# A change to a kernel

A Trainium2 kernel in raw Bass. Each change is traced through the code before it is run; then its result is given, and at the end why.

## The inputs

From the reference program:

~~~python
D_MODEL = 1024
BATCH = 1
SEQ = 256
DEPTH = 1
DEC_BATCH = 8
DEC_SEQ = 1
PAST_LEN = 2048
PAGE_SIZE = 128
POOL_WIDTH = D_MODEL // 2
POOL_GROUPS = 4
POOL_GROUP_DIM = POOL_WIDTH // POOL_GROUPS
POOL_WINDOWS = (2, 4, 8, 16)
POOL_HIST = max(POOL_WINDOWS) - 1
MLSTM_WIDTH = D_MODEL - POOL_WIDTH
MLSTM_HEADS = 4
HEAD_DIM = MLSTM_WIDTH // MLSTM_HEADS
CHUNK = 128
MIX_WIDTH = POOL_WIDTH + MLSTM_WIDTH
IN_COLS = POOL_WIDTH + 4 * MLSTM_WIDTH + 2 * MLSTM_HEADS
N_EXPERTS = 32
TOP_K = 4
D_FF = D_MODEL
SWIGLU_ALPHA = 1.702
SWIGLU_LIMIT = 7.0
MOE_BLOCK = 128
PLE_DIM = 256
DN_ALPHA = (2 * DEPTH) ** 0.25
DN_BETA = (8 * DEPTH) ** -0.25
LN_EPS = 1e-5
F32 = jnp.float32
kernel_name = 'hybrid_pool_mlstm_moe_deepnorm_step'
_drawn_inputs = setup_inputs
def setup_inputs(seed: int = 0) -> dict:
    key = jax.random.key(seed)
    ks = jax.random.split(key, 27)
    def nrm(k, shape, s):
        return s * jax.random.normal(k, shape, F32)
    H, dh = MLSTM_HEADS, HEAD_DIM
    return {
        'x_prompt': nrm(ks[0], (BATCH, SEQ, D_MODEL), 1.0),
        'x_sample': nrm(ks[1], (DEC_BATCH, DEC_SEQ, D_MODEL), 1.0),
        'state_pool': nrm(ks[2], (DEPTH, DEC_BATCH, POOL_HIST, POOL_WIDTH), 1.0),
        'state_mlstm_C': nrm(ks[3], (DEPTH, DEC_BATCH, H, dh, dh), 0.1),
        'state_mlstm_n': nrm(ks[4], (DEPTH, DEC_BATCH, H, dh), 0.1),
        'state_mlstm_m': nrm(ks[5], (DEPTH, DEC_BATCH, H), 0.5),
        'p_prompt': nrm(ks[6], (DEPTH, BATCH, SEQ, PLE_DIM), 1.0),
        'p_sample': nrm(ks[7], (DEPTH, DEC_BATCH, DEC_SEQ, PLE_DIM), 1.0),
        'w_in': nrm(ks[8], (DEPTH, D_MODEL, IN_COLS), D_MODEL ** -0.5),
        'b_i': nrm(ks[9], (DEPTH, H), 0.1),
        'b_f': jax.random.uniform(ks[10], (DEPTH, H), F32, 3.0, 6.0),
        'w_pool': nrm(ks[11], (DEPTH, POOL_GROUPS, POOL_GROUP_DIM, POOL_GROUP_DIM), POOL_GROUP_DIM ** -0.5),
        'pool_scale': 1.0 + nrm(ks[12], (DEPTH, POOL_WIDTH), 0.1),
        'mh_g': 1.0 + nrm(ks[13], (DEPTH, MLSTM_WIDTH), 0.1),
        'w_out': nrm(ks[14], (DEPTH, MIX_WIDTH, D_MODEL), DN_BETA * MIX_WIDTH ** -0.5),
        'ln1_g': 1.0 + nrm(ks[15], (DEPTH, D_MODEL), 0.1),
        'ln1_b': nrm(ks[16], (DEPTH, D_MODEL), 0.02),
        'w_router': nrm(ks[17], (DEPTH, D_MODEL, N_EXPERTS), D_MODEL ** -0.5),
        'b_router': nrm(ks[18], (DEPTH, N_EXPERTS), 0.01),
        'w_mlp1': nrm(ks[19], (DEPTH, N_EXPERTS, D_MODEL, 2 * D_FF), D_MODEL ** -0.5),
        'b_mlp1': nrm(ks[20], (DEPTH, N_EXPERTS, 2 * D_FF), 0.02),
        'w_mlp2': nrm(ks[21], (DEPTH, N_EXPERTS, D_FF, D_MODEL), DN_BETA * D_FF ** -0.5),
        'b_mlp2': nrm(ks[22], (DEPTH, N_EXPERTS, D_MODEL), 0.02),
        'ln2_g': 1.0 + nrm(ks[23], (DEPTH, D_MODEL), 0.1),
        'ln2_b': nrm(ks[24], (DEPTH, D_MODEL), 0.02),
        'w_ple': nrm(ks[25], (DEPTH, PLE_DIM, D_MODEL), DN_BETA * PLE_DIM ** -0.5),
        'w_ple_gate': nrm(ks[26], (DEPTH, D_MODEL, D_MODEL), D_MODEL ** -0.5),
    }
def setup_inputs(seed=0):
    import zlib
    import numpy as np
    out = dict(_drawn_inputs(seed))
    spreads = {}
    factors = {'b_router': 3.347, 'b_mlp1': 8.0, 'b_mlp2': 6.29, 'ln2_b': 2.974}
    for name, (base, spread) in spreads.items():
        noise = np.random.default_rng([zlib.crc32(name.encode()), seed]).standard_normal(out[name].shape)
        drawn = base * np.exp(spread * noise) if base else spread * noise
        out[name] = __import__('jax').numpy.asarray(drawn.astype(out[name].dtype))
    for name, factor in factors.items():
        out[name] = (out[name] * factor).astype(out[name].dtype)
    return out
~~~

## The kernel

This version passes the check below. Parts that the changes do not touch are left out, as marked.

~~~python
from contextlib import ExitStack
import numpy as np
import concourse.bass as bass
from concourse import mybir
F32 = mybir.dt.float32
BF16 = mybir.dt.bfloat16
I32 = mybir.dt.int32
U32 = mybir.dt.uint32
ALU = mybir.AluOpType
ACT = mybir.ActivationFunctionType
AX = mybir.AxisListType
P = 128
D = 1024
KD = D // P
SEQ = 256
SAMPLES = 8
TOK = SEQ + SAMPLES
CHUNKS = [(0, P), (P, P), (SEQ, SAMPLES)]
# ... lines 19 to 24 left out
EXPERTS = 32
# ... lines 26 to 28 left out
BLOCK = 64
PASSES = -(-TOK // BLOCK)
STEP = 4
TABLE = PASSES * EXPERTS + 2 * STEP
GTABLE = TABLE + 1
FAR = 16384.0
ALPHA = 2.0 ** 0.25
# ... lines 36 to 47 left out
C_ID, C_CAUSAL, C_BEFORE, C_ONES, C_SLOT = 0, 128, 256, 384, 512
# ... lines 49 to 58 left out
C_END = C_PLACE + TABLE
# ... lines 60 to 81 left out
def build(nc, consts, x_prompt, x_sample, state_pool, state_C, state_n, state_m, p_prompt, p_sample,
# ... lines 83 to 86 left out
    with ExitStack() as ctx:
        def sb(name, shape, dt=F32):
            return ctx.enter_context(nc.sbuf_tensor(name, shape, dt))
        sems = {}
        def sem(name):
            if name not in sems:
                sems[name] = ctx.enter_context(nc.semaphore(name))
            return sems[name]
        ctx.enter_context(nc.allow_non_contiguous_dma(reason="gate columns and small states"))
        ring = sb("ring", [P, SLOTS, SLOT])
        cst = sb("cst", [P, C_END])
# ... lines 98 to 109 left out
        ln1_row = pool_side[:, 0:D]
# ... lines 111 to 119 left out
        bank = [ctx.enter_context(nc.psum_tensor(f"bank{b}", [P, 512], F32)) for b in range(8)]
# ... lines 121 to 128 left out
        TURNED = {0: ((bank[6], 0), (bank[7], 0)), 2: ((bank[1], 256),), 1: ((bank[6], 0), (bank[7], 0))}
        ident = cst[:, C_ID:C_ID + P]
        ones = cst[:, C_ONES:C_ONES + P]
        eps = cst[:, C_EPS:C_EPS + 1]
        xtok = xreg[:, 0:3 * D].rearrange("p (c d) -> p c d", c=3)
# ... lines 134 to 164 left out
        before16 = sb("before16", [P, P], BF16)[:, :]
        ones16 = sb("ones16", [P, P], BF16)[:, :]
        mask = sb("mask", [P, 3, EXPERTS], BF16)[:, :, :]
# ... lines 168 to 172 left out
        s_bn = stat[0:STATES, 16:22]
        s_mv = stat[0:STATES, 22:24]
        h_bn = sb("h_bn", [P, HEADS, 6])
# ... lines 176 to 182 stand in the diff
        ln1_cols = small[:, 142:158].rearrange("p (s k) -> p s k", s=2)
        ln1_shift = [stat[:, 58 + c:59 + c] for c in range(3)]
        sdiag = scol[0:STATES, 3, :]
        scq = sb("scq", [P, STATES])[:, :]
        ln1_rows_of_pairs = sb("ln1_rows_of_pairs", [P, 2, KD])[:, :, :]
        s_spread = small[0:2 * HEADS, 54:86]
        ukeep = sb("ukeep", [P, 4, HIST + SAMPLES])
        SMALL_OUTS = 8
# ... lines 191 to 215 left out
        pos_table = part(3 * TABLE).rearrange("p (c n) -> p c n", c=3)
        gate_table = part(3 * GTABLE).rearrange("p (c n) -> p c n", c=3)
        assert off[0] <= T_O * TOK
        onehot = part(3 * BLOCK).rearrange("p (c s) -> p c s", c=3)
        places = part(3 * 2 * EXPERTS).rearrange("p (c r e) -> p c r e", c=3, r=2)
        xgT = part(512).rearrange("p (q h s) -> p q h s", q=4, h=2)
# ... lines 222 to 229 left out
        early_wple = moe[:, glu_at + 512:glu_at + 512 + 2 * D].rearrange("p (k n) -> p k n", k=2)
        assert glu_at + 512 + 2 * D <= TILES * TOK
        early_p = hist_mix[:, 512:1024].rearrange("p (i k) -> p i k", i=2)
        early_pT = moe[:, glu_at:glu_at + 2 * (P + SAMPLES)].rearrange("p (k n) -> p k n", k=2)
        mix_flat = mixT[:, :, :].rearrange("p k n -> p (k n)")
        eout = mix_flat[:, 0:512]
        hotT = mix_flat[:, 512:512 + 2 * TOK].rearrange("p (b t) -> p b t", b=2)
        combine_in = mix_flat[:, 0:512 + 2 * TOK]
        embedded_rows = mix_flat[:, 1088:1088 + D]
        embedded_samples = hist_mix[:, 768:1024]
# ... lines 240 to 247 left out
        place_parts = sb("place_parts", [2 * EXPERTS, TOK], BF16)[:, :]
        far_row = place_parts[0:1, 0:3 * EXPERTS]
# ... lines 250 to 252 left out
        x1T = xT
# ... lines 254 to 277 left out
        def gate_out(c):
            return ring[:, 10 + c, 0:D]
# ... lines 280 to 285 stand in the diff
                      1: (bank[5][:, :], bank[0][:, 0:256], bank[2][:, 0:256])}
        PIECES = {0: (slice(0, 512), slice(512, 1024)), 1: (slice(0, 512), slice(512, 768), slice(768, 1024))}
# ... lines 288 to 292 left out
        before = [2 if s < 4 else 1 if s < 10 else 0 for s in range(SLOTS)]
        @block.sync
        def _(sp):
            for c in (0, 1, 2):
                t0, n = CHUNKS[c]
                src = x_prompt[0, t0:t0 + n, :] if c < 2 else x_sample[:, 0, :]
                sp.dma_start(xtok[0:n, c, :], src).then_inc(sem(f"x_in{c}"), 16)
# ... lines 300 to 311 left out
            sp.dma_start(cst[:, C_ID + P:C_END], consts[:, C_ID + P:C_END]).then_inc(sem("cst_in"), 16)
# ... lines 313 to 371 left out
            for c in range(2):
                sp.dma_start(xtok[:, c, :], x_prompt[0, c * P:(c + 1) * P, :]).then_inc(sem("x_again"), 16)
            sp.wait_ge(sem("rest_cleared"), 1)
            sp.dma_start(xtok[0:SAMPLES, 2, :], x_sample[:, 0, :]).then_inc(sem("x_again"), 16)
# ... lines 376 to 389 left out
            sp.dma_start(early_wple, w_ple[0].rearrange("(k p) n -> p k n", p=P)).then_inc(sem("ple_in"), 16)
            sp.wait_ge(sem("mix_ps"), 3)
# ... lines 392 to 394 left out
            sp.wait_ge(sem("mix_ps"), 5)
# ... lines 396 to 419 left out
            npass = sp.value_load(extra[0:1, 0:1], min_val=0, max_val=PASSES - 1) + 1
# ... lines 421 to 432 left out
            sp.dma_start(ring[:, 4, :].rearrange("p (k n) -> p k n", k=2),
                         w_ple[0].rearrange("(k p) n -> p k n", p=P)).then_inc(sem("ple_in"), 16)
# ... lines 435 to 455 left out
            sp.wait_ge(sem("small_out"), 16 * SMALL_OUTS)
        @block.tensor
        def _(pe):
# ... lines 459 to 553 left out
            def sample_rows(i):
# ... lines 555 to 559 left out
                pe.transpose(bank[6][0:STATES, i * HD:(i + 1) * HD], scol[:, i, :], ident).then_inc(sem("srow_ps"), 1)
# ... lines 561 to 616 left out
              .then_inc(sem("wsum_ps"), 1)
            project(19)
            pe.wait_ge(sem("terms_done"), 1)
# ... lines 620 to 625 stand in the diff
                    for k in ks:
                        w = ring[:, k // 2, :].rearrange("p (k n) -> p k n", k=2)
                        last = pe.matmul(banks[half][0:n, :], mixT[:, k, t0:t0 + n],
                                         w[:, k % 2, half * 512:half * 512 + 512], start=(k == 0), stop=(k == KD - 1))
                    if ks[-1] == KD - 1:
                        last.then_inc(sem("mix_ps"), 1)
            def turn_rows(c, half, ready):
                n = CHUNKS[c][1]
                pe.wait_ge(sem("rows_summed"), ready)
                b, at = TURNED[c][half]
                for k in range(4 if c < 2 else KD):
                    kk = 4 * half + k
                    width = n if c == 2 else P
                    last = pe.transpose(b[:, at + k * width:at + k * width + n],
                                        xtok[0:n, c, kk * P:(kk + 1) * P], ident[0:n, 0:n])
                last.then_inc(sem("x1T_ps"), 1)
            def router(c, done):
                t0, n = CHUNKS[c]
                pe.wait_ge(sem("x1T_done"), done)
                for k in range(KD):
                    q = k % 4
                    last = pe.matmul(logits_bank[c][32 * q:32 * q + EXPERTS, 0:n], wrout[:, k, :], x1T[:, k, t0:t0 + n],
                                     start=(k < 4), stop=(k >= 4))
                last.then_inc(sem("part_ps"), 1)
# ... lines 650 to 658 left out
            first, second = (bank[0], bank[1]), (bank[2], bank[5])
# ... lines 660 to 664 left out
            pe.transpose(bank[7][0:STATES, 0:P], scq, ident).then_inc(sem("scq_ps"), 1)
# ... lines 666 to 673 left out
            pe.transpose(bank[3][0:HEADS, 0:P], CT[:, :, HD], ident).then_inc(sem("cfin_ps"), 1)
# ... lines 675 to 691 left out
            last.then_inc(sem("mix_ps"), 1)
            pe.wait_ge(sem("pT_done"), 1)
            turn_rows(0, 0, 1)
            turn_rows(0, 1, 2)
            mix(1, second, range(4, KD), (0,))
            pe.wait_ge(sem("wsum_ready"), 2)
            router(0, 2)
            turn_rows(2, 0, 3)
# ... lines 700 to 745 stand in the diff
                        last = pe.matmul(bank[2][BLOCK * h:BLOCK * (h + 1), :], where, rows_, start=(c == 0), stop=(c == 2))
                last.then_inc(sem("gathered"), 1)
            def turn_places():
                pe.wait_ge(sem("passes_ready"), 1)
                for c, (t0, n) in enumerate(CHUNKS):
                    last = pe.transpose(bank[3][0:2 * EXPERTS, t0:t0 + n],
                                        places[0:n, c].rearrange("p r e -> p (r e)"), ident[0:n, 0:n])
                last.then_inc(sem("pos_ps"), 1)
# ... lines 754 to 778 left out
                elif u % 2 == 0:
                    missing = 1 if closing and s == slot_of(0) else 0
                    pe.wait_ge(sem(f"slot{s}"), i4 * 12 + 16 * (before[s] + landings(u) - missing))
# ... lines 782 to 788 stand in the diff
                        col = FF * t + 512 * q
                        pe.matmul(bank[q][BLOCK * t:BLOCK * (t + 1), :], sel[:, j % 2, 0:BLOCK],
                                  bias_parts[:, col:col + 512], start=True, stop=False)
                def product(k, rows_, q):
                    for t in range(2):
                        col = FF * t + 512 * q
                        last = pe.matmul(bank[q][BLOCK * t:BLOCK * (t + 1), :], xgT[:, k % 4, k // 4, :],
                                         rows_[:, col:col + 512], start=False, stop=(k == KD - 1))
                    return last
                for k in range(KD):
# ... lines 799 to 804 stand in the diff
                    else:
                        landed(u, i4, closing)
# ... lines 807 to 824 left out
                    elif k == 5:
                        combine(2, (j + 1) % 2)
# ... lines 827 to 833 stand in the diff
                if final_one:
                    for _ in range(2):
                        pe.matmul(bank[2][:, 0:384], ident, xtok[:, 0, 0:384], start=True, stop=True)
# ... lines 837 to 849 left out
                for k in range(8):
# ... lines 851 to 856 left out
                    for h in range(2):
                        last = pe.matmul(bank[4][BLOCK * h:BLOCK * (h + 1), :], aT[:, m, BLOCK * t:BLOCK * (t + 1)],
                                         w[:, k % 2, 512 * h:512 * h + 512], start=False, stop=(k == 7))
# ... lines 860 to 875 stand in the diff
            with pe.Fori(0, npass * EXPERTS - STEP, STEP) as n:
                for j in range(STEP):
                    expert(n + j, j)
            for j in range(STEP):
# ... lines 880 to 886 stand in the diff
            pe.wait_ge(sem("out_done"), npass * EXPERTS + 1)
            done = npass * (3 * EXPERTS)
            pe.wait_ge(sem("comb_read"), done + 1)
            pe.wait_ge(sem("hotT_done"), npass * EXPERTS)
            combine(0, (STEP - 1) % 2, LAST_BANKS[0])
            combine(2, (STEP - 1) % 2, LAST_BANKS[2])
            pe.wait_ge(sem("xg_copied"), npass * EXPERTS)
# ... lines 894 to 898 left out
            def embedding():
                for half in range(2):
# ... lines 901 to 903 left out
                    last.then_inc(sem("ple_ps"), 1)
            def turn_x2(c, before):
                n = CHUNKS[c][1]
                for half in range(2):
# ... lines 908 to 910 left out
                    for k in range(4):
                        kk = 4 * half + k
# ... lines 913 to 925 left out
            pe.wait_ge(sem("ple_in"), 32)
# ... lines 927 to 935 left out
            pe.wait_ge(sem("ple_done"), 5)
# ... lines 937 to 947 left out
        def _(dve):
            counts = {}
            def step(ins, name="dve_chain"):
                counts[name] = counts.get(name, 0) + 1
                ins.then_inc(sem(name), 1)
                dve.wait_ge(sem(name), counts[name])
            TT = dve.tensor_tensor
            TS = dve.tensor_scalar
            STT = dve.scalar_tensor_tensor
# ... lines 957 to 971 left out
            def more(ins, name="dve_chain"):
                counts[name] = counts.get(name, 0) + 1
                ins.then_inc(sem(name), 1)
# ... lines 975 to 1087 left out
            dve.engine_nop().then_inc(sem("vtok_done"), 1)
# ... lines 1089 to 1097 left out
            dve.wait_ge(sem("dve_chain"), counts["dve_chain"])
            dve.engine_nop().then_inc(sem("num_done"), 1)
# ... lines 1100 to 1103 left out
            def head(c, num, dsum):
# ... lines 1105 to 1111 left out
                dve.wait_ge(sem("dve_chain"), counts["dve_chain"])
                for h in range(HEADS):
                    more(dve.bn_aggr(h_mv[:, h, :], h_bn[:, h, :]), "h_mv_ready")
                dve.wait_ge(sem("h_mv_ready"), counts["h_mv_ready"])
# ... lines 1116 to 1131 left out
            dve.memset(xtok[:, 2, 0:D // 2], 0.0).then_inc(sem("rest_cleared"), 1)
# ... lines 1133 to 1138 left out
            dve.wait_ge(sem("dve_chain"), counts["dve_chain"])
# ... lines 1140 to 1143 left out
            dve.wait_ge(sem("dve_chain"), counts["dve_chain"])
            dve.engine_nop().then_inc(sem("num_done"), 1)
# ... lines 1146 to 1150 left out
            dve.wait_ge(sem("dve_chain"), counts["dve_chain"])
# ... lines 1152 to 1166 left out
            for h in range(HEADS):
                ins = STT(mixT[:, 4 + h, SEQ:TOK],
                          bank[7][:, P:P + STATES].rearrange("p (b h) -> p h b", h=HEADS)[:, h, :], mhg[:, h:h + 1],
                          proj[:, T_O + h, SEQ:TOK], ALU.mult, ALU.mult)
# ... lines 1171 to 1181 stand in the diff
                step(dve.reciprocal(row_rstd[c][0:n, :], row_rstd[c][0:n, :]))
                step(TS(ln1_shift[c][0:n, :], row_mv[c][0:n, 0:1], row_rstd[c][0:n, :], -1.0, ALU.mult, ALU.mult),
                     "ln1_scale")
                more(STT(row_term[0:n, c, :], row_terms[0:n, 0:EXPERTS], ln1_shift[c][0:n, :],
                         row_terms[0:n, EXPERTS:2 * EXPERTS], ALU.mult, ALU.add))
            def residual(c, half, b):
# ... lines 1188 to 1193 stand in the diff
                dve.wait_ge(sem("dve_chain"), counts["dve_chain"])
                dve.wait_ge(sem("logits_ps"), i + 1)
                step(STT(logits[0:n, c, :], logits_bank[c][0:n, P:P + EXPERTS], row_rstd[c][0:n, :], row_term[0:n, c, :],
                         ALU.mult, ALU.add))
# ... lines 1198 to 1205 left out
            def peak_of(i):
                c = ORDER[i]
                n = CHUNKS[c][1]
                more(TS(peak[0:n, c:c + 1], top[0:n, c, 0:1], -1.0, None, ALU.mult), "top_ready")
            def gates_of(i):
                c = ORDER[i]
                n = CHUNKS[c][1]
                dve.wait_ge(sem("top_exp"), i + 1)
# ... lines 1214 to 1218 left out
            for half in range(2):
                dve.wait_ge(sem("mix_ps"), half + 1)
# ... lines 1221 to 1229 left out
            moments(2, "row_mv")
            dve.wait_ge(sem("mix_ps"), 4)
            residual(1, 0, bank[2])
# ... lines 1233 to 1274 stand in the diff
                        s = slice(512 * h, 512 * h + 512)
                        ins = STT(total[:, c, s], ins_bank[h][:, :], gate_table[:, c, bass.ds(n, 1)], total[:, c, s],
                                  ALU.mult, ALU.add)
# ... lines 1278 to 1283 left out
            def expert(n, j, final_one=False):
# ... lines 1285 to 1287 left out
                dve.wait_ge(sem("gathered"), n + 1)
# ... lines 1289 to 1295 left out
                for q in range(2):
# ... lines 1297 to 1301 left out
                    TS(glu[:, q, :], hb[:, 0, :], LIMIT, None, ALU.min).then_inc(sem("halves_ready"), 1)
                    TS(lin[:, q, :], hb[:, 1, :], LIMIT, -LIMIT, ALU.min, ALU.max).then_inc(sem("halves_ready"), 1)
                    dve.wait_ge(sem("halves_ready"), n * 4 + 2 * q + 2)
                    STT(lin[:, q, :], lin[:, q, :], 1.0, glu[:, q, :], ALU.add, ALU.mult).then_inc(sem("h_read"), 1)
# ... lines 1306 to 1309 left out
                if not final_one:
                    hot_turned(n + 1, (j + 1) % 2)
                    turned(n + 1)
                dve.wait_ge(sem("comb_read"), n * 3 + 4)
# ... lines 1314 to 1344 stand in the diff
            for i in range(3):
                gates_of(i)
            begin_sum(total[:, 1, :], 1, "total_ready")
            dve.wait_ge(sem("passes_ready"), 1)
            npass = dve.value_load(extra[0:1, 0:1], min_val=0, max_val=PASSES - 1) + 1
# ... lines 1350 to 1356 left out
            def last_sum(c):
# ... lines 1358 to 1362 left out
                dve.engine_nop().then_inc(sem("comb_read"), 1)
# ... lines 1364 to 1380 left out
            def output(c, s, sig, embedded, rows=None):
# ... lines 1382 to 1384 left out
                dve.wait_ge(sem("ple_done"), embedded)
# ... lines 1386 to 1411 left out
        def _(act):
            act.dma_start(ident, consts[:, C_ID:C_ID + P]).then_inc(sem("x_in0"), 16)
# ... lines 1414 to 1430 left out
            act.copy(gate_parts, bank[6][:, 0:TOK]).then_inc(sem("gates_done"), 1)
            act.wait_ge(sem("gates_ps"), 2)
            act.wait_ge(sem("gate_in"), 48)
            act.activation(gates[:, :], bank[6][0:2 * HEADS, 0:TOK], ACT.Identity, bias=gbias).then_inc(sem("gates_done"), 1)
# ... lines 1435 to 1449 left out
            def bias_part(part_):
                r = slice(0, (3 - part_) * EXPERTS)
                act.copy(bias_parts[r, :], bsrc[r, :]).then_inc(sem("bias_cast"), 1)
# ... lines 1453 to 1466 left out
            for src, dst in ((s_gate[:, 0:1], S_DW), (s_col[S_INTER], S_SC)):
                act.activation(s_col[dst], src, ACT.Exp, bias=s_col[S_NM]).then_inc(sem("s_exp_done"), 1)
# ... lines 1469 to 1473 left out
            act.copy(ktok[:, 1], bank[5][:, :].rearrange("p (h d) -> p h d", h=HEADS)).then_inc(sem("ktok_done"), 1)
# ... lines 1475 to 1480 left out
            def root(out_, in_, name):
                act.activation(out_, in_, ACT.Sqrt, bias=eps[0:in_.shape[0], :]).then_inc(sem(name), 1)
# ... lines 1483 to 1489 left out
            act.copy(vtok[:, 1, :, 0:HD], bank[3][:, :].rearrange("p (h d) -> p h d", h=HEADS)).then_inc(sem("vtok_done"), 1)
# ... lines 1491 to 1496 left out
            act.copy(row_terms, bank[7][:, 0:2 * EXPERTS]).then_inc(sem("terms_done"), 1)
            empty_tile(19)
            act.wait_ge(sem("cfin_ps"), 1)
            act.copy(urow[:, :], bank[7][0:HIST + SAMPLES, :]).then_inc(sem("cfin_done"), 1)
# ... lines 1501 to 1506 left out
            act.copy(ncol_out[:, :], bank[3][0:HEADS, 0:P]).then_inc(sem("cfin_done"), 1)
            act.copy(Cfin, bank[4][:, :].rearrange("p (h d) -> p h d", h=HEADS)).then_inc(sem("cfin_done"), 1)
            def ln1_root(i, c):
                n = CHUNKS[c][1]
                act.wait_ge(sem("row_mv"), i + 1)
                root(row_rstd[c][0:n, :], row_mv[c][0:n, 1:2], "row_rstd")
            def ln1_rows(i, c, turned):
                n = CHUNKS[c][1]
                act.wait_ge(sem("ln1_scale"), i + 1)
                act.wait_ge(sem("x1T_ps"), turned)
                for half in range(2):
                    x = xtok[0:n, c, 512 * half:512 * half + 512]
                    act.activation(x, x, ACT.Identity, bias=ln1_shift[c][0:n, :], scale=row_rstd[c][0:n, :])\
                       .then_inc(sem("ln1_ready"), 1)
            def turned_rows(c, half, count):
                t0, n = CHUNKS[c]
                b, at = TURNED[c][half]
                ks, width = (4, P) if c < 2 else (KD, n)
                act.wait_ge(sem("x1T_ps"), count)
# ... lines 1526 to 1531 stand in the diff
                act.copy(LOGIT_PARTS[c], logits_bank[c][:, 0:CHUNKS[c][1]]).then_inc(sem("part_done"), 1)
            def top_exp(i):
                c = ORDER[i]
                n = CHUNKS[c][1]
                act.wait_ge(sem("top_ready"), i + 1)
                act.activation(weight[0:n, c, :], logits[0:n, c, :], ACT.Exp, bias=peak[0:n, c:c + 1])\
                   .then_inc(sem("top_exp"), 1)
            act.wait_ge(sem("pT_ps"), 1)
            act.wait_ge(sem("shT_done"), 1)
            act.copy(early_pT, bank[6][:, :].rearrange("p (k n) -> p k n", k=2)[:, :, 0:P + SAMPLES]).then_inc(sem("pT_done"), 1)
            ln1_root(0, 0)
            act.wait_ge(sem("mix_ps"), 3)
# ... lines 1544 to 1546 left out
            turned_rows(0, 0, 1)
            turned_rows(0, 1, 2)
            ln1_rows(0, 0, 2)
            parts_out(0)
            ln1_root(1, 2)
            turned_rows(2, 0, 3)
# ... lines 1553 to 1562 stand in the diff
            for half in range(2):
                act.dma_start(eout[BLOCK * half:BLOCK * half + 1, :], ln1_b[0:1, 512 * half:512 * half + 512])\
                   .then_inc(sem("ln1_in"), 16)
            def embedded_early(half):
                act.wait_ge(sem("ple_ps"), half + 2)
                act.copy(embedded_rows[:, 512 * half:512 * half + 512], EMBED_BANKS[1][half][:, :]).then_inc(sem("ple_done"), 1)
            embedded_early(0)
            for i in range(3):
                top_exp(i)
            def expert(n, j, final_one=False):
                for q in range(2):
                    act.wait_ge(sem("halves_ready"), n * 4 + 2 * q + 1)
                    act.activation(sig[:, q, :], glu[:, q, :], ACT.Sigmoid, scale=SIG).then_inc(sem("sig_ready"), 1)
                if not final_one:
                    act.wait_ge(sem("gathered"), n + 2)
                    act.copy(hist_mix[:, 0:512], bank[2][:, :]).then_inc(sem("xg_copied"), 1)
                act.wait_ge(sem("aT_ps"), n + 1)
                act.copy(aT, bank[3][:, :].rearrange("p (m s) -> p m s", m=4)).then_inc(sem("aT_done"), 1)
                act.wait_ge(sem("units_used"), n * UNITS + UNITS)
                act.copy(eout, bank[4][:, :]).then_inc(sem("out_done"), 1)
            act.wait_ge(sem("gathered"), 1)
            act.copy(hist_mix[:, 0:512], bank[2][:, :]).then_inc(sem("xg_copied"), 1)
            warm = stat[:, 57:58]
            act.activation(warm, eps, ACT.Sigmoid)
            embedded_early(1)
            act.wait_ge(sem("ple_done"), 3)
            act.nop().then_inc(sem("out_done"), 1)
            act.wait_ge(sem("gates_table"), 2)
            for q in range(1, 4):
                act.copy(gate_table[32 * q:32 * q + SAMPLES, 2, :], gate_table[0:SAMPLES, 2, :])\
# ... lines 1593 to 1598 left out
            act.wait_ge(sem("ple_ps"), 3)
            act.copy(part_high, xtok[0:SAMPLES, 2, :]).then_inc(sem("part_cast"), 1)
# ... lines 1601 to 1604 left out
            act.copy(part_mid, xtok[0:SAMPLES, 2, :]).then_inc(sem("part_cast"), 1)
            act.wait_ge(sem("part_cast"), 2)
            act.copy(sample_parts[32:32 + SAMPLES, :], part_mid).then_inc(sem("sample_moved"), 1)
            act.wait_ge(sem("part_rest"), 2)
            act.copy(sample_parts[0:SAMPLES, :], part_high).then_inc(sem("sample_moved"), 1)
            act.wait_ge(sem("sample_moved"), 11)
            act.wait_ge(sem("passes_ready"), 1)
            npass = act.value_load(extra[0:1, 0:1], min_val=0, max_val=PASSES - 1) + 1
# ... lines 1613 to 1619 left out
            act.copy(pT, P_BANK.rearrange("p (k t) -> p k t", k=2)).then_inc(sem("pT_done"), 1)
            act.activation(warm, eps, ACT.Sqrt)
            def last_root(i, c):
                n = CHUNKS[c][1]
                act.wait_ge(sem("row_mv"), i + 4)
# ... lines 1625 to 1633 left out
            def embedded():
                for half in range(2):
                    act.wait_ge(sem("ple_ps"), 4 + half)
                    act.copy(ring[:, 0, 512 * half:512 * half + 512], EMBED_BANKS[0][half][:, :]).then_inc(sem("ple_done"), 1)
# ... lines 1638 to 1646 left out
            act.wait_ge(sem("comb_read"), npass * (3 * EXPERTS) + 3)
# ... lines 1648 to 1656 left out
            for q in range(4):
                act.copy(ring[0:SAMPLES, 2, 256 * q:256 * q + 256], embedded_samples[32 * q:32 * q + SAMPLES, :])\
                   .then_inc(sem("ple_done"), 1)
# ... lines 1660 to 1666 left out
        def _(pool):
            chain = [0]
            def step(ins):
                chain[0] += 1
                ins.then_inc(sem("pool_chain"), 1)
                pool.wait_ge(sem("pool_chain"), chain[0])
# ... lines 1673 to 1676 left out
            for g, w in enumerate(WINDOWS):
# ... lines 1678 to 1686 left out
                first = window[:, src, 16:32]
# ... lines 1688 to 1698 left out
                pool.engine_nop().then_inc(sem("z_ready"), 1)
# ... lines 1700 to 1707 left out
            pool.engine_nop().then_inc(sem("scq_parts"), 1)
# ... lines 1709 to 1714 left out
            pool.engine_nop().then_inc(sem("wr_ready"), 1)
# ... lines 1716 to 1721 left out
            pool.engine_nop().then_inc(sem("Cnew_done"), 1)
            pool.wait_ge(sem("cfin_done"), 3)
            pool.dma_start(pool_sample[0, :, HIST - 1, :], urow[HIST:HIST + SAMPLES, :]).then_inc(sem("small_out"), 16)
            pool.dma_start(C_prompt[0, 0].rearrange("h v k -> v h k"), Cfin).then_inc(sem("small_out"), 16)
            pool.dma_start(n_prompt[0, 0], ncol_out[:, :]).then_inc(sem("small_out"), 16)
            pool.dma_start(m_prompt[0].rearrange("b h -> h b"), m2).then_inc(sem("small_out"), 16)
            pool.wait_ge(sem("srow_ready"), 3)
            pool.dma_start(n_sample[0].rearrange("b h k -> (b h) k"), srow[:, SN, :]).then_inc(sem("small_out"), 16)
            pool.dma_start(m_sample.rearrange("o b h -> (b h) o"), s_col[S_M]).then_inc(sem("small_out"), 16)
            pool.dma_start(pool_sample[0, :, 0:HIST - 1, :], state_pool[0, :, 1:HIST, :]).then_inc(sem("small_out"), 16)
            pool.dma_start(pool_prompt[0, 0], urow[0:HIST, :]).then_inc(sem("small_out"), 16)
# ... lines 1733 to 1738 stand in the diff
                pool.wait_ge(sem("gate4_ready"), i + 1)
                step(pool.tensor_scalar(table, weight[0:n, c, :].unsqueeze(1).to_broadcast([n, PASSES, EXPERTS]),
                                        gate_sum[0:n, c, 1:2], None, ALU.mult))
            pool.engine_nop().then_inc(sem("gates_table"), 1)
            rows_ = xtok[0:SAMPLES, 2, :]
            pool.wait_ge(sem("sample_begun"), 1)
            pool.wait_ge(sem("gathered"), 1)
            pool.wait_ge(sem("part_cast"), 1)
            pool.tensor_tensor(rows_, rows_, part_high, ALU.subtract).then_inc(sem("part_rest"), 1)
            pool.wait_ge(sem("part_cast"), 2)
            pool.tensor_tensor(sample_parts[64:64 + SAMPLES, :], rows_, part_mid, ALU.subtract).then_inc(sem("part_rest"), 1)
# ... lines 1750 to 1770 left out
~~~

## The check

Each version is built for the chip and then run in the instruction-level simulator with its race detector on. The run must end, and the outputs must be finite and agree with the reference within bounds. A version can fail by a data race, a semaphore race, a deadlock, NaN or inf, wrong values, a read of memory that it has not written, or a refusal by the build. The simulator fills memory that was never written with NaN and refuses most reads of bytes that still belong to an earlier tile.

## Change 1, to the kernel above

~~~diff
--- before.py
+++ after.py
@@ -176,7 +176,7 @@
         h_mv = stat[:, 30:38].rearrange("p (h m) -> p h m", h=HEADS)
         h_rstd = stat[:, 38:42]
         ln_bn = stat[:, 42:54]
-        row_bn = [ln_bn, h_bn[:, 0:2, :].rearrange("p h s -> p (h s)"), h_bn[:, 2:4, :].rearrange("p h s -> p (h s)")]
+        row_bn = [ln_bn, h_bn[:, 0:4, :].rearrange("p h s -> p (h s)"), sb("ln_bn2", [P, 12])]
         row_mv = [stat[:, 30 + 2 * c:32 + 2 * c] for c in range(3)]
         row_rstd = [stat[:, 38 + c:39 + c] for c in range(3)]
         ln2_cols = small[:, 126:142].rearrange("p (s k) -> p s k", s=2)
@@ -280,6 +280,7 @@
         def final(c, n):
             return total[0:n, c, :] if c < 2 else xtok[0:n, 2, :]
         LAST_BANKS = {0: (bank[7], bank[4]), 1: (bank[2], bank[3]), 2: (bank[5], bank[0])}
+        EARLY_PLACES = bank[4][:, 256:256 + 2 * EXPERTS]
         P_BANK = bank[1][:, 0:2 * P]
         EMBED_BANKS = {0: (bank[1], bank[6]), 1: (bank[4], bank[7]), 2: (bank[5],)}
         GATE_BANKS = {0: (bank[5][:, :], bank[0][:, :]), 2: (bank[1][:, 0:256],),
@@ -620,6 +621,12 @@
             for g in range(4):
                 last = pe.transpose(bank[7][0:HIST + SAMPLES, g * P:(g + 1) * P], ukeep[:, g, :], ident)
             last.then_inc(sem("cfin_ps"), 1)
+            def turn_quarter(quarter):
+                pe.wait_ge(sem("rows_summed"), 5 + quarter)
+                b, at = TURNED[1][1]
+                for k in range(2 * quarter, 2 * quarter + 2):
+                    last = pe.transpose(b[:, at + k * P:at + k * P + P], xtok[:, 1, (4 + k) * P:(5 + k) * P], ident)
+                last.then_inc(sem("x1T_ps"), 1)
             def mix(c, banks, ks, halves=(0, 1)):
                 t0, n = CHUNKS[c]
                 for half in halves:
@@ -700,46 +707,63 @@
             logit_rows(0)
             router(2, 3)
             mix(1, second, range(4, 6), (1,))
+            turn_rows(1, 0, 4)
             logit_rows(1)
             mix(1, second, range(6, KD), (1,))
-            turn_rows(1, 0, 4)
-            turn_rows(1, 1, 5)
+            turn_quarter(0)
+            turn_quarter(1)
+            router(1, 6)
             def early_embedding(half, ks):
                 for k in ks:
                     last = pe.matmul(EMBED_BANKS[1][half][:, :], early_pT[:, k, 0:P],
                                      early_wple[:, k, 512 * half:512 * half + 512], start=(k == 0), stop=(k == 1))
                 if ks[-1] == 1:
                     last.then_inc(sem("ple_ps"), 1)
-            pe.wait_ge(sem("ple_in"), 16)
-            for k in range(2):
-                for q in range(4):
-                    last = pe.matmul(EMBED_BANKS[2][0][32 * q:32 * q + SAMPLES, 0:256], early_pT[:, k, P:P + SAMPLES],
-                                     early_wple[:, k, 256 * q:256 * q + 256], start=(k == 0), stop=(k == 1))
-            last.then_inc(sem("ple_ps"), 1)
-            router(1, 5)
+            def early_samples():
+                for k in range(2):
+                    for q in range(4):
+                        last = pe.matmul(EMBED_BANKS[2][0][32 * q:32 * q + SAMPLES, 0:256], early_pT[:, k, P:P + SAMPLES],
+                                         early_wple[:, k, 256 * q:256 * q + 256], start=(k == 0), stop=(k == 1))
+                last.then_inc(sem("ple_ps"), 1)
             def count_places(a, later):
                 m = CHUNKS[a][1]
-                pe.matmul(bank[3][:, a * EXPERTS:(a + 1) * EXPERTS], before16[0:m, :], mask[0:m, a, :],
-                          start=False, stop=False)
+                if a == 1:
+                    pe.matmul(bank[3][:, EXPERTS:2 * EXPERTS], before16[0:m, :], mask[0:m, 1, :], start=False, stop=False)
                 for c in later:
                     pe.matmul(bank[3][:, c * EXPERTS:(c + 1) * EXPERTS], ones16[0:m, :], mask[0:m, a, :],
                               start=False, stop=False)
                 return pe.matmul(bank[3][:, 3 * EXPERTS:4 * EXPERTS], ones16[0:m, :], mask[0:m, a, :],
                                  start=False, stop=(a == 1))
+            def gather_chunk(c):
+                m = CHUNKS[c][1]
+                for h in range(2):
+                    last = pe.matmul(bank[2][BLOCK * h:BLOCK * (h + 1), :], onehot[0:m, c, 0:BLOCK],
+                                     xtok[0:m, c, 512 * h:512 * h + 512], start=(c == 0), stop=(c == 1))
+                return last
             pe.wait_ge(sem("mask_ready"), 2)
             pe.wait_ge(sem("mix2_done"), 4)
+            pe.matmul(EARLY_PLACES, ones16[0:1, :], far_row[:, 0:2 * EXPERTS], start=True, stop=False)
+            pe.matmul(EARLY_PLACES[:, 0:EXPERTS], before16, mask[:, 0, :], start=False, stop=False)
+            pe.matmul(EARLY_PLACES[:, EXPERTS:2 * EXPERTS], ones16, mask[:, 0, :], start=False, stop=False)
+            pe.matmul(EARLY_PLACES[:, EXPERTS:2 * EXPERTS], before16[0:SAMPLES, :], mask[0:SAMPLES, 2, :],
+                      start=False, stop=True).then_inc(sem("pos_ps"), 1)
             pe.matmul(bank[3][:, 0:3 * EXPERTS], ones16[0:1, :], far_row, start=True, stop=False)
-            count_places(0, (2, 1))
+            count_places(0, (1,))
             count_places(2, (1,))
             logit_rows(2)
-            early_embedding(0, (0, 1))
+            pe.wait_ge(sem("ple_in"), 16)
+            early_samples()
+            pe.wait_ge(sem("ln1_ready"), 4)
+            pe.wait_ge(sem("onehot_ready"), 1)
+            gather_chunk(0)
+            gather_chunk(2)
             pe.wait_ge(sem("mask_ready"), 3)
             count_places(1, ()).then_inc(sem("pos_ps"), 1)
-            early_embedding(1, (0,))
+            early_embedding(0, (0,))
             def gather(n):
                 for c, (_, m) in enumerate(CHUNKS):
                     for h in range(2):
-                        if c < 2 or n is None:
+                        if c < 2:
                             where, rows_ = onehot[0:m, c, 0:BLOCK], xtok[0:m, c, 512 * h:512 * h + 512]
                         else:
                             where, rows_ = onehot16, sample_parts[:, 512 * h:512 * h + 512]
@@ -782,7 +806,6 @@
             def expert(n, j, closing=False):
                 i4 = n - j
                 final_one = closing and j == STEP - 1
-                pe.wait_ge(sem("xgT_done"), n + 1)
                 pe.wait_ge(sem("h_read"), n * 2 + 1)
                 for t in range(2):
                     for q in range(2):
@@ -799,6 +822,7 @@
                     u = UNITS * j + k
                     s = slot_of(u)
                     rows_ = ring[:, s, :]
+                    pe.wait_ge(sem("xgT_done"), n * KD + k + 1)
                     if closing and j == 0 and k < len(late):
                         pe.wait_ge(sem("late_in"), 16 * len(late))
                         rows_ = late[k]
@@ -827,7 +851,7 @@
                 if not final_one:
                     if j == 0:
                         pe.wait_ge(sem("sample_moved"), 11)
-                    pe.wait_ge(sem("onehot_ready"), n * 3 + 5)
+                    pe.wait_ge(sem("onehot_ready"), n * 3 + 6)
                     gather(n + 1)
                     pe.wait_ge(sem("hotT_done"), n + 1)
                     spread_places((j + 1) % 2)
@@ -860,16 +884,17 @@
                     if k % 2 == 1:
                         last.then_inc(sem("units_used"), 1)
             pe.wait_ge(sem("ln1_ready"), 6)
-            pe.wait_ge(sem("onehot_ready"), 1)
-            gather(None)
+            pe.wait_ge(sem("onehot_ready"), 2)
+            gather_chunk(1).then_inc(sem("gathered"), 1)
+            early_embedding(0, (1,))
             turn_places()
             pe.wait_ge(sem("xg_copied"), 1)
             turn_gathered()
+            early_embedding(1, (0, 1))
             pe.wait_ge(sem("places_split"), 1)
             pe.wait_ge(sem("ple_done"), 1)
-            pe.wait_ge(sem("onehot_ready"), 2)
+            pe.wait_ge(sem("onehot_ready"), 3)
             spread_places(0)
-            early_embedding(1, (1,))
             pe.wait_ge(sem("ln1_in"), 48)
             pe.wait_ge(sem("passes_ready"), 1)
             npass = pe.value_load(extra[0:1, 0:1], min_val=0, max_val=PASSES - 1) + 1
@@ -880,7 +905,7 @@
                 expert(npass * EXPERTS - STEP + j, j, True)
             pe.wait_ge(sem("p_in"), 48)
             pe.wait_ge(sem("h_read"), npass * (2 * EXPERTS) + 1)
-            pe.wait_ge(sem("xgT_done"), npass * EXPERTS)
+            pe.wait_ge(sem("xgT_done"), npass * (EXPERTS * KD))
             for k in range(2):
                 last = pe.transpose(P_BANK[:, k * P:(k + 1) * P], ring[:, 5, k * P:(k + 1) * P], ident)
             last.then_inc(sem("pT_ps"), 1)
@@ -1171,11 +1196,17 @@
             ins.then_inc(sem("shT_done"), 1)
             def half_stats(c, half, x):
                 n = CHUNKS[c][1]
-                more(dve.bn_stats(row_bn[c][0:n, 6 * half:6 * half + 6], x))
+                if c != 1:
+                    more(dve.bn_stats(row_bn[c][0:n, 6 * half:6 * half + 6], x))
+                else:
+                    for i in range(x.shape[-1] // 256):
+                        piece = 2 * half + i
+                        more(dve.bn_stats(row_bn[1][:, 6 * piece:6 * piece + 6], x[:, 256 * i:256 * i + 256]))
             def moments(c, name):
                 n = CHUNKS[c][1]
+                width = 24 if c == 1 else 12
                 dve.wait_ge(sem("dve_chain"), counts["dve_chain"])
-                more(dve.bn_aggr(row_mv[c][0:n, :], row_bn[c][0:n, :]), name)
+                more(dve.bn_aggr(row_mv[c][0:n, :], row_bn[c][0:n, 0:width]), name)
             def ln1_scale(i, c):
                 n = CHUNKS[c][1]
                 dve.wait_ge(sem("row_rstd"), i + 1)
@@ -1188,6 +1219,9 @@
                 x = xtok[:, c, 512 * half:512 * half + 512]
                 step(STT(x, x, ALPHA, b[:, :], ALU.mult, ALU.add), "rows_summed")
                 half_stats(c, half, x)
+            def residual_quarter(quarter):
+                x = xtok[:, 1, 512 + 256 * quarter:768 + 256 * quarter]
+                step(STT(x, x, ALPHA, bank[5][:, 256 * quarter:256 * quarter + 256], ALU.mult, ALU.add), "rows_summed")
             def route(i):
                 c = ORDER[i]
                 n = CHUNKS[c][1]
@@ -1233,42 +1267,55 @@
             route(0)
             ln1_scale(1, 2)
             route(1)
-            peak_of(0)
-            peak_of(1)
             dve.wait_ge(sem("mix_ps"), 5)
-            residual(1, 1, bank[5])
+            for quarter in range(2):
+                residual_quarter(quarter)
+            for quarter in range(2):
+                more(dve.bn_stats(row_bn[1][:, 12 + 6 * quarter:18 + 6 * quarter],
+                                  xtok[:, 1, 512 + 256 * quarter:768 + 256 * quarter]))
             moments(1, "row_mv")
-            step(dve.memset(combine_in, 0.0))
-            for half in range(2):
-                more(dve.memset(hotT[BLOCK * half:BLOCK * half + 1, 1, :], 1.0))
-            dve.engine_nop().then_inc(sem("sum_cleared"), 1)
+            first = pos_table[:, :, 0:EXPERTS]
+            def place_rows(c):
+                counted = bank[3][:, EXPERTS:2 * EXPERTS] if c == 1 else EARLY_PLACES[:, EXPERTS * c // 2:EXPERTS * c // 2 + EXPERTS]
+                more(STT(first[:, c], mask[:, c], -FAR, counted, ALU.mult, ALU.add))
+            def first_hot(c):
+                return TT(onehot[:, c], cst[:, C_SLOT:C_SLOT + BLOCK], pos_table[:, c, 0:1].to_broadcast([P, BLOCK]),
+                          ALU.is_equal)
+            dve.wait_ge(sem("pos_ps"), 1)
+            place_rows(0)
+            place_rows(2)
             ln1_scale(2, 1)
+            dve.wait_ge(sem("dve_chain"), counts["dve_chain"])
+            more(first_hot(0))
+            more(first_hot(2), "onehot_ready")
             route(2)
-            dve.wait_ge(sem("pos_ps"), 1)
-            first = pos_table[:, :, 0:EXPERTS]
-            step(STT(first, mask, -FAR, bank[3][:, 0:3 * EXPERTS].rearrange("p (c e) -> p c e", c=3), ALU.mult, ALU.add))
-            def one_hot(n, parity, chunks=2):
-                TT(onehot[:, 0:chunks], cst[:, C_SLOT:C_SLOT + BLOCK].unsqueeze(1).to_broadcast([P, chunks, BLOCK]),
-                   pos_table[:, 0:chunks, bass.ds(n, 1)].to_broadcast([P, chunks, BLOCK]), ALU.is_equal)\
-                  .then_inc(sem("onehot_ready"), 1)
-                if chunks == 2:
+            dve.wait_ge(sem("pos_ps"), 2)
+            place_rows(1)
+            dve.wait_ge(sem("dve_chain"), counts["dve_chain"])
+            first_hot(1).then_inc(sem("onehot_ready"), 1)
+            def one_hot(n, parity):
+                if n is not None:
+                    TT(onehot[:, 0:2], cst[:, C_SLOT:C_SLOT + BLOCK].unsqueeze(1).to_broadcast([P, 2, BLOCK]),
+                       pos_table[:, 0:2, bass.ds(n, 1)].to_broadcast([P, 2, BLOCK]), ALU.is_equal)\
+                      .then_inc(sem("onehot_ready"), 1)
                     TT(onehot16, cst[0:3 * 32, C_SLOT:C_SLOT + BLOCK],
                        pos_table[0:3 * 32, 2, bass.ds(n, 1)].to_broadcast([3 * 32, BLOCK]), ALU.is_equal)\
                       .then_inc(sem("onehot_ready"), 1)
+                else:
+                    n = 0
                 dve.tensor_copy(sel[:, parity, :], cst[0:3 * EXPERTS, bass.ds(n + C_SEL, 1)]
                                 .to_broadcast([3 * EXPERTS, P])).then_inc(sem("onehot_ready"), 1)
             def hot_turned(n, parity):
                 dve.wait_ge(sem("hotT_ps"), n + 1)
                 TS(hotT[:, parity, :], bank[5][:, 0:TOK], cst[:, bass.ds(n + C_PLACE, 1)], None, ALU.is_equal)\
                   .then_inc(sem("hotT_done"), 1)
-            def ln1_over(i):
-                return ln1_rows_of_pairs[:, i, :].rearrange("p (h q) -> p q h", h=2).unsqueeze(3).to_broadcast([P, 4, 2, BLOCK])
             def turned(n):
                 dve.wait_ge(sem("xgT_ps"), n + 1)
-                TT(xgT, bank[6][:, :].rearrange("p (q h s) -> p q h s", q=4, h=2), ln1_over(0), ALU.mult)\
-                  .then_inc(sem("xgT_scaled"), 1)
-                dve.wait_ge(sem("xgT_scaled"), n + 1)
-                TT(xgT, xgT, ln1_over(1), ALU.add).then_inc(sem("xgT_done"), 1)
+                for k in range(KD):
+                    q, h = k % 4, k // 4
+                    TS(xgT[:, q, h, :], bank[6][:, :].rearrange("p (q h s) -> p q h s", q=4, h=2)[:, q, h, :],
+                       ln1_rows_of_pairs[:, 0, 4 * h + q:4 * h + q + 1], ln1_rows_of_pairs[:, 1, 4 * h + q:4 * h + q + 1],
+                       ALU.mult, ALU.add).then_inc(sem("xgT_done"), 1)
             def accumulate(c, n, ins_bank):
                 if c < 2:
                     for h in range(2):
@@ -1314,31 +1361,32 @@
             dve.wait_ge(sem("dve_chain"), counts["dve_chain"])
             dve.engine_nop().then_inc(sem("h_read"), 1)
             dve.engine_nop().then_inc(sem("comb_read"), 1)
-            one_hot(0, 0, 3)
             more(dve.tensor_copy(places, first.unsqueeze(2).to_broadcast([P, 3, 2, EXPERTS])))
-            peak_of(2)
             step(dve.tensor_reduce(gsum[:, 0:1], bank[3][:, 3 * EXPERTS:4 * EXPERTS], AX.X, ALU.max))
             step(TS(idx4, cst[:, C_LIM:C_LIM + 4], gsum[:, 0:1], None, ALU.is_lt))
             step(dve.tensor_reduce(gsum[:, 1:2], idx4, AX.X, ALU.add))
             dve.wait_ge(sem("dve_chain"), counts["dve_chain"])
             step(dve.tensor_copy(extra[:, :], gsum[:, 1:2]), "passes_ready")
+            one_hot(None, 0)
+            def begin_sum(dst, c, name):
+                n = CHUNKS[c][1]
+                step(STT(dst, xtok[0:n, c, :], ALPHA, ln1_row[0:n, :], ALU.mult, ALU.mult), name)
+            dve.wait_ge(sem("pos_ps"), 3)
+            step(dve.tensor_copy(place_parts, bank[3][0:2 * EXPERTS, 0:TOK]))
+            lower = slice(EXPERTS, 2 * EXPERTS)
+            step(TT(place_parts[lower, :], bank[3][lower, 0:TOK], place_parts[lower, :], ALU.subtract), "places_split")
+            dve.wait_ge(sem("small_out"), 16 * SMALL_OUTS)
+            turned(0)
+            for i in range(3):
+                peak_of(i)
             more(dve.memset(sample_sum, 0.0))
             for c in range(3):
                 more(TT(pos_table[:, c, EXPERTS:PASSES * EXPERTS].rearrange("p (b e) -> p b e", b=PASSES - 1),
                         first[:, c, :].unsqueeze(1).to_broadcast([P, PASSES - 1, EXPERTS]),
                         cst[:, C_BLK + 1:C_BLK + PASSES].unsqueeze(2).to_broadcast([P, PASSES - 1, EXPERTS]), ALU.add))
-            def begin_sum(dst, c, name):
-                n = CHUNKS[c][1]
-                step(STT(dst, xtok[0:n, c, :], ALPHA, ln1_row[0:n, :], ALU.mult, ALU.mult), name)
+            hot_turned(0, 0)
             dve.wait_ge(sem("ln1_in"), 16)
             begin_sum(total[:, 0, :], 0, "total_ready")
-            dve.wait_ge(sem("pos_ps"), 2)
-            step(dve.tensor_copy(place_parts, bank[3][0:2 * EXPERTS, 0:TOK]))
-            lower = slice(EXPERTS, 2 * EXPERTS)
-            step(TT(place_parts[lower, :], bank[3][lower, 0:TOK], place_parts[lower, :], ALU.subtract), "places_split")
-            dve.wait_ge(sem("small_out"), 16 * SMALL_OUTS)
-            turned(0)
-            hot_turned(0, 0)
             dve.wait_ge(sem("ple_ps"), 3)
             dve.wait_ge(sem("dve_chain"), counts["dve_chain"])
             begin_sum(sample_row, 2, "sample_begun")
@@ -1526,6 +1574,12 @@
                 act.copy(x1T[:, 4 * half:4 * half + ks, t0:t0 + n],
                          b[:, at:at + ks * width].rearrange("p (k t) -> p k t", k=ks)[:, :, 0:n])\
                    .then_inc(sem("x1T_done"), 1)
+            def turned_quarter(quarter):
+                b, at = TURNED[1][1]
+                act.wait_ge(sem("x1T_ps"), 5 + quarter)
+                act.copy(x1T[:, 4 + 2 * quarter:6 + 2 * quarter, P:2 * P],
+                         b[:, at + 2 * P * quarter:at + 2 * P * quarter + 2 * P].rearrange("p (k t) -> p k t", k=2))\
+                   .then_inc(sem("x1T_done"), 1)
             def parts_out(i):
                 c = ORDER[i]
                 act.wait_ge(sem("part_ps"), i + 1)
@@ -1553,10 +1607,11 @@
             parts_out(1)
             ln1_rows(1, 2, 3)
             turned_rows(1, 0, 4)
-            turned_rows(1, 1, 5)
+            turned_quarter(0)
+            turned_quarter(1)
             ln1_root(2, 1)
             parts_out(2)
-            ln1_rows(2, 1, 5)
+            ln1_rows(2, 1, 6)
             act.wait_ge(sem("ple_ps"), 1)
             act.copy(embedded_samples, EMBED_BANKS[2][0][:, 0:256]).then_inc(sem("ple_done"), 1)
             act.wait_ge(sem("sum_cleared"), 1)
@@ -1733,6 +1788,11 @@
             step(pool.memset(gate_table, 0.0))
             step(pool.memset(gate_table[:, :, 0:1], ALPHA))
             pool.engine_nop().then_inc(sem("gates_table"), 1)
+            pool.wait_ge(sem("mix_ps"), 3)
+            step(pool.memset(combine_in, 0.0))
+            for half in range(2):
+                step(pool.memset(hotT[BLOCK * half:BLOCK * half + 1, 1, :], 1.0))
+            pool.engine_nop().then_inc(sem("sum_cleared"), 1)
             for i, c in enumerate(ORDER):
                 n = CHUNKS[c][1]
                 table = gate_table[0:n, c, 1:1 + PASSES * EXPERTS].rearrange("p (b e) -> p b e", b=PASSES)
~~~

### Trace

1. The hunks, in order.
- `row_bn`: chunk 1 gets 24 columns of `h_bn`, and chunk 2 gets a new `ln_bn2`.
- `EARLY_PLACES` is bank 4, columns 256:320.
- `turn_quarter` transposes into bank 7 and increments `x1T_ps`.
- PE middle: quarters replace `turn_rows(1, 1, 5)`. `router(1, 6)` moves up. Places for chunks 0 and 2 go to bank 4. `gather_chunk` writes bank 2 in two steps. The early embeddings (banks 4, 7, 5) move.
- PE loop: `xgT_done` becomes 8 per expert, and the `onehot_ready` base becomes 3.
- PE prologue: `gather_chunk(1)`, then `turn_places`, then the wait on `xg_copied`.
- DVE: statistics in pieces, `residual_quarter`, per-chunk places and one-hots, per-k `turned`. The clear of `combine_in` is removed, and all three `peak_of` calls move after `turned(0)`.
- ACT: `turned_quarter` and count 6.
- Pool: clears `combine_in` after `mix_ps` 3.

2. Statistics. `h_bn` is [P, 4, 6], so 24 columns. Half 0 of chunk 1 fills pieces 0 and 1 (columns 0:12). The two later `bn_stats` fill 12:18 and 18:24. `moments` waits on `dve_chain` and aggregates 24 columns. Chunks 0 and 2 use 12. All are written before they are read.

3. Counts of `x1T_ps` and `x1T_done`. Chunk 0 gives 1 and 2, chunk 2 gives 3, `turn_rows(1, 0, 4)` gives 4, and the quarters give 5 and 6. `rows_summed`: `turn_quarter` waits for 5 + quarter, and the two `residual_quarter` steps follow the four earlier halves or rows. ACT waits for 5 and 6, then `ln1_rows(2, 1, 6)`. Consistent.

4. Can ACT read bank 7 while PE writes it? `turned_quarter(0)` reads bank 7 columns 0:256 after `x1T_ps` 5. `turn_quarter(1)` writes columns 256:512 after `rows_summed` 6. No printed wait puts the second behind the ACT copy. The Trainium skill's PSUM page says a TensorE write and a ScalarE read of one bank and quadrant at the same moment collide, even at different columns. The bytes are disjoint, and overlap depends on timing, so this is a possible fault on some schedules. It stays open.

5. Does the Pool clear run over live `mixT`? `combine_in` spans columns 0:1040, and k = 0..3 of `mixT` spans 0:1056. After the increment that gives `mix_ps` 3, the printed PE calls use only k from 4 up: `mix(1, second, range(4, KD), (0,))`, then `range(4, 6)` and `range(6, KD)`. The k < 4 products are therefore issued before it, and the skill's TensorE page gives matmuls program-order completion. The read side is closed.
DVE later writes `hotT[:, 0]` in `hot_turned(0, 0)`. PE issues `spread_places(0)` only after `xg_copied` 1, and ACT reaches that copy after `act.wait_ge(sem("sum_cleared"), 1)`. Closed too.

6. `EARLY_PLACES`. The first matmul has `start=True` over 64 columns, and three more accumulate on it. `EXPERTS * c // 2` gives 0 for chunk 0 and 32 for chunk 2, matching the writes. Is it overwritten early? `early_embedding(0, (0,))` covers bank 4 but follows `mask_ready` 3, which belongs to the third `route`. DVE issues both `place_rows` and waits on `dve_chain` before `route(2)`. Closed by that wait. Bank 3 keeps chunk 1 and the totals, both started by the `far_row` matmul.
The definition of `logits_bank` is left out, so its overlap with banks 2 and 4 is not judged.

7. `onehot_ready`. `first_hot(2)` gives 1, `first_hot(1)` gives 2, the `sel` copy gives 3. Expert n issues `one_hot` for n+1, giving 3 + 3(n+1) = 3n + 6, and PE waits for `n * 3 + 6`. n = 0 gives 6, n = 31 gives 99. Equal.
Does value 1 cover `first_hot(0)`, which increments only `dve_chain`? Four `STT` writes of `mixT` likewise publish by the last one's `shT_done`, and the skill calls the Vector queue strict FIFO. No failure is shown here.

8. `xgT_done`. `turned(n)` adds 8. PE waits for `n * KD + k + 1`, with k = 0..7 in write order. The final wait is for `npass * (EXPERTS * KD)`. `pos_ps` is 1 early, 2 from `count_places(1, ())`, 3 from `turn_places`, and DVE waits for 1, 2, 3. Good.

9. Follow the three moved `peak_of` calls. They are the only printed increments of `top_ready`: `more(TS(peak...), "top_ready")`. Who waits? ACT `top_exp(i)`: `act.wait_ge(sem("top_ready"), i + 1)`. Its position in ACT's stream is after `embedded_early(0)` and before `act.wait_ge(sem("gathered"), 1)` with the copy that increments `xg_copied`.
The new DVE stream reads: `one_hot(None, 0)`, wait `pos_ps` 3, `places_split`, wait `small_out`, `turned(0)`, then `for i in range(3): peak_of(i)`.
`turned(0)` begins with `dve.wait_ge(sem("xgT_ps"), 1)`.

10. Who supplies `xgT_ps` 1? PE runs `pe.wait_ge(sem("xg_copied"), 1)` and then `turn_gathered()`. That helper's body is left out, but it is the transposition of the gathered rows that `turned` reads from bank 6. Could `xg_copied` reach 1 elsewhere? The final PE wait is for `npass * EXPERTS`: one prologue copy plus one per non-final expert makes exactly that. So the first increment is ACT's prologue copy, behind `top_exp`.

11. Run it with values.
- ACT: `ple_done` 1, the `sum_cleared` wait passes, `embedded_early(0)` passes on `ple_ps` 2, then `top_exp(0)` waits for `top_ready` 1 with the value 0.
- PE: `gather_chunk(1)` done, `ple_ps` 2, `turn_places` done, then waits for `xg_copied` 1 with the value 0.
- DVE: `places_split` done, then waits for `xgT_ps` 1 with the value 0, three `peak_of` calls behind it.
Could `route` raise `top_ready`? Its tail is left out, but three peaks match three waits of i + 1, and in the old order `peak_of(0)` and `peak_of(1)` came before `sum_cleared` and `peak_of(2)` before `turned(0)`. The cycle was absent there and is present now: DVE waits for PE, PE for ACT, ACT for DVE.

12. Weighing. Step 11 is a three-engine cycle that no timing can break, in the prologue, before any expert. The bank 7 overlap in step 4 comes earlier in time but needs the accesses to coincide and touches disjoint bytes, so it ranks second. No new operand is illegal: the clear on Pool is in SBUF, and the per-k `TS` has one PSUM tensor input. The run is forecast to stop in a deadlock.

Verdict before the run: it deadlocks (chance of passing: 3 in 100).

### Result

The version failed with a data race.

~~~text
PsumBankConflict: PSUM bank conflict (core 0): Activation READ(bank7) and the earlier PE WRITE(bank7) both use PSUM bank 7, partitions 0-31, and nothing orders them: the earlier instruction is PE instruction #397 and engine Activation is only synchronized with PE instructions through #395.
Prior Instruction I-1341 :  PE Matmult out=[dt.float32@bank7_set+384:[[512, 128], [1, 128]]] in=[dt.float32@cst_set:[[1084, 128], [1, 128]], dt.float32@xreg_set+1920:[[3080, 128], [1, 128]]] start_tensor_calc=True stop_tensor_calc=True is_transpose=True tile_size=(128, 128) tile_position=(0, 0)  update:S[x1T_ps]++1
Current Instruction I-4397 : ACT TensorCopy wait:S[x1T_ps]>=5 out=[dt.float32@xT_set+1184:[[2112, 128], [264, 2], [1, 128]]] in=[dt.float32@bank7_set:[[512, 128], [1, 256]]]  update:S[x1T_done]++1
~~~

## Trying a fix

Step 4 found this: PE instruction #397, bank 7 column 384, belongs to `turn_quarter(1)`; Activation's `x1T_ps` 5 read is ordered only through #395. PE must wait for the quarter 0 copy, `x1T_done` 5. Step 11's separate `peak_of` cycle needs those calls before `turned(0)`.

~~~diff
--- before.py
+++ after.py
@@ -624,4 +624,6 @@
             def turn_quarter(quarter):
                 pe.wait_ge(sem("rows_summed"), 5 + quarter)
+                if quarter == 1:
+                    pe.wait_ge(sem("x1T_done"), 5)
                 b, at = TURNED[1][1]
                 for k in range(2 * quarter, 2 * quarter + 2):
@@ -1376,8 +1378,8 @@
             lower = slice(EXPERTS, 2 * EXPERTS)
             step(TT(place_parts[lower, :], bank[3][lower, 0:TOK], place_parts[lower, :], ALU.subtract), "places_split")
+            for i in range(3):
+                peak_of(i)
             dve.wait_ge(sem("small_out"), 16 * SMALL_OUTS)
             turned(0)
-            for i in range(3):
-                peak_of(i)
             more(dve.memset(sample_sum, 0.0))
             for c in range(3):
~~~

`x1T_done` is 4 after `turned_rows(1, 0, 4)` and 5 after quarter 0, so the second transposes follow the read; ACT needs nothing later from PE for that copy. The peaks now follow `places_split`, letting `top_exp` and then `xg_copied` proceed. No count changes. The main risk is a hidden conflict in bank 2 or 4 through the left-out `logits_bank`, or in another moved early operation. Chance of passing: 72 in 100.

The patched version passed the check.

The patched version was not run on a chip. The new wait orders the second quarter's writes behind ScalarE's read, so it cures the conflict and gives up only the overlap of those transposes with that copy. Another bank for the second quarter would also do, if no other engine is using that bank then; the printed code does not settle which bank is free. No run tested the `peak_of` move alone: the cycle rests on the printed waits, and on left-out bodies for `xgT_ps`. The peaks no longer follow `turned(0)`.

## Why change 1 failed

A PSUM bank and quadrant may be used by one engine at a time, even where the columns differ; the rule comes from the message and the Trainium skill's PSUM page. By that page a chip would be harmed whenever the accesses overlap, with a `PSUM_COLLISION` and mostly wrong data read.

In the kernel before the change, `turn_rows(1, 1, 5)` finished all four transposes before its one increment, and the copy waited for that.

The trace in hindsight. Step 4 found the faulty pair and its missing wait. Step 12 ranked it second because it "needs the accesses to coincide and touches disjoint bytes". Disjoint bytes were no defence, as step 4's own citation said. It was also assumed, unchecked, that the race detector needs an actual overlap, whereas it reports "nothing orders them". The quarters come before `gather_chunk(1)` in PE's stream and before `top_exp` in ACT's, so this pair is met before the cycle.

The cycle of steps 9 to 11 follows from the printed waits and from what step 10 infers of `turn_gathered()`. The first run stopped earlier and the patched version lacks the cycle, so no run showed it; it is likely real.

Step 7 closed `first_hot(0)` by analogy with the `mixT` writes and by queue order. The patched version leaves that code alone and passed.

To carry over. When one PSUM transfer is split into pieces with a semaphore count each, check that every later piece's write waits for the other engine's read of the earlier piece, or that the read waits for the last piece's count, or that the later piece uses another bank or other 32-partition quadrants of the same bank. Rank such an unordered pair by its place in program order, ahead of any later deadlock.
